# A change to a kernel

A Trainium2 kernel in raw Bass. Each change is traced through the code before it is run; then its result is given, and at the end why.

## The inputs

From the reference program:

~~~python
D_MODEL = 1024
BATCH = 1
SEQ = 512
DEPTH = 2
N_META = 16
BLOCK_Q = 128
MIX_WIDTH = D_MODEL // 2
V_HEAD_DIM = 64
MLA_HEADS = MIX_WIDTH // V_HEAD_DIM
QK_NOPE_DIM = 64
QK_ROPE_DIM = 32
QK_HEAD_DIM = QK_NOPE_DIM + QK_ROPE_DIM
Q_LORA_RANK = 3 * D_MODEL // 8
KV_LORA_RANK = D_MODEL // 4
ROPE_BASE = 10000.0
CONV_WIDTH = MIX_WIDTH
CONV_K = 3
S5_WIDTH = MIX_WIDTH
S5_GROUP = 16
S5_GROUPS = S5_WIDTH // S5_GROUP
S5_STATE = 64
N_BRANCH = 3
D_FF = 128 * ((8 * D_MODEL // 3 + 127) // 128)
ALPHA = (2.0 * DEPTH) ** 0.25
BETA = (8.0 * DEPTH) ** -0.25
LN_EPS = 1e-5
RMS_EPS = 1e-6
IN_SPLITS = (Q_LORA_RANK, KV_LORA_RANK, QK_ROPE_DIM, CONV_WIDTH, CONV_WIDTH, CONV_WIDTH, S5_WIDTH, N_BRANCH * D_MODEL)
D_IN = sum(IN_SPLITS)
kernel_name = "hybrid_mla_shortconv_s5_deepnorm_macaron"
~~~

The reference program's inputs, by name, type and shape:

~~~text
x: float32 [1, 512, 1024]
meta: float32 [16, 1024]
ffn1_w_gate: float32 [2, 1024, 2816]
ffn1_w_up: float32 [2, 1024, 2816]
ffn1_w_down: float32 [2, 2816, 1024]
ln1_g: float32 [2, 1024]
ln1_b: float32 [2, 1024]
w_in: float32 [2, 1024, 5792]
mla_q_norm_g: float32 [2, 384]
mla_w_uq: float32 [2, 384, 768]
mla_kv_norm_g: float32 [2, 256]
mla_w_ukv: float32 [2, 256, 1024]
mla_w_o: float32 [2, 512, 1024]
conv_w: float32 [2, 3, 512]
conv_b: float32 [2, 512]
conv_w_out: float32 [2, 512, 1024]
s5_a_re: float32 [2, 32, 64]
s5_a_im: float32 [2, 32, 64]
s5_log_dt: float32 [2, 32]
s5_b_re: float32 [2, 32, 64, 16]
s5_b_im: float32 [2, 32, 64, 16]
s5_c_re: float32 [2, 32, 16, 64]
s5_c_im: float32 [2, 32, 16, 64]
s5_d: float32 [2, 32, 16]
s5_w_glu: float32 [2, 512, 512]
s5_b_glu: float32 [2, 512]
s5_w_out: float32 [2, 512, 1024]
w_o: float32 [2, 1024, 1024]
ln2_g: float32 [2, 1024]
ln2_b: float32 [2, 1024]
ffn2_w_gate: float32 [2, 1024, 2816]
ffn2_w_up: float32 [2, 1024, 2816]
ffn2_w_down: float32 [2, 2816, 1024]
ln3_g: float32 [2, 1024]
ln3_b: float32 [2, 1024]
~~~

## The kernel

This version passes the check below. Parts that the changes do not touch are left out, as marked.

~~~python
import numpy as np
import concourse.bass as bass
from concourse import mybir
from contextlib import ExitStack
P = 128
D_MODEL, SEQ, DEPTH, N_META = 1024, 512, 2, 16
L = SEQ + N_META
HALF = L // 2
TB = 3
SUM_AT = 272
MIX = D_MODEL // 2
HEADS, NOPE, ROPE, VDIM = 8, 64, 32, 64
# ... lines 13 to 19 left out
KD, NF, MT = D_MODEL // P, D_FF // P, MIX // P
# ... lines 21 to 24 left out
KT = [(i * P, min(P, L - i * P)) for i in range((L + P - 1) // P)]
NQ = len(KT)
EDGE = KT[-1][1]
QT = [(0, EDGE)] + [(EDGE + i * P, P) for i in range(NQ - 1)]
EDGE_AT = 400
# ... lines 30 to 46 left out
WHOLE = KD // 2
FFN_TAKES = (len(PARTS) - 1) * KD + WHOLE
TAKES = 2 * FFN_TAKES + WHOLE
HALF_BANK = [(0, 2, 1, 3), (0, 2, 0, 2)]
# ... lines 51 to 58 left out
B_HEAD = B_GLU + MT
B_MERGE = B_HEAD + 4 * HEADS
# ... lines 61 to 65 left out
GROUPS_AT, UNIT_AT, DOWN_AT, UNITS, F2_COLS = {}, {}, [], [], []
for part, (f0, nf) in enumerate(PARTS):
    for q in range(nf // 2):
        GROUPS_AT[part, q] = len(F2_COLS)
# ... lines 70 to 116 left out
PC_QG, PC_KG = 48, 51
# ... lines 118 to 134 left out
def stream(l):
    return OWN if l == DEPTH - 1 else EVERY
# ... lines 137 to 142 left out
    def done(self, ins):
        ins.then_inc(self.sem, 1)
        self.n += 1
        self.wait()
    def wait(self):
        at = self.base + self.n
# ... lines 149 to 159 left out
def build(nc, t):
# ... lines 161 to 164 left out
    with ctx:
# ... lines 166 to 178 left out
        xh, _ = new("x_hi", [P, KD, L], f32r)
        xhf = xh.bitcast(f32)
        xl, o = new("x_lo", [P, KD, L], f32r)
        xlf = xl.bitcast(f32)
# ... lines 183 to 214 left out
        small, _ = new("softmax_cols", [P, 4, 2 * NQ])
# ... lines 216 to 255 left out
        V = at("v", [P, NQ, HEADS * VDIM], f32, U(36))
        PT = at("probs_T", [P, NQ, L], f32, U(41))
# ... lines 258 to 260 left out
        vb = at("v_head", [P, 2, NQ, VDIM], f32, stat_off + 3 * UNIT)
# ... lines 262 to 285 left out
        ps = ctx.enter_context(nc.psum_tensor("ps", [P, 8, 512], f32))
        apart = lambda k, sp=EVERY: ps[:, 2 * k:2 * k + 2, 0:sp.half]
        def pair(k, sp=EVERY):
            if sp.one_bank:
                return ps[:, 2 * k, :].rearrange("p (h t) -> p h t", h=2)
            return apart(k, sp)
# ... lines 292 to 294 left out
            return 2 + i % 2
        def beside_pair(i, b):
            return 3 - i % 2
        def q_pair(i, b):
            return 3 if (i, b) == (0, 0) else own_pair(i, 0) if b else own_pair(i - 1, 1)
        def k_pair(i):
            return 1 if i == 0 else beside_pair(i - 1, 1)
# ... lines 302 to 308 stand in the diff
        w_loaded = [sem(f"w_loaded{s}") for s in range(RAW)]
        w_rounded, w_split, chunk_done = sem("w_rounded"), sem("w_split"), sem("chunk_done")
        const_in, out_written = sem("const_in"), sem("out_written")
        x_ready = [sem("x_ready_a"), sem("x_ready_b")]
        z_half = [sem("z_half_a"), sem("z_half_b")]
        half_done, ln_dev, ln_root = sem("half_done"), sem("ln_dev"), sem("ln_root")
        ln_out = [sem("ln_out_a"), sem("ln_out_b")]
# ... lines 316 to 318 left out
        dve_step, passed = sem("dve_step"), sem("passed")
# ... lines 320 to 322 left out
        ln_mean, ln_var, ln_scaled, ln_hi = sem("ln_mean"), sem("ln_var"), sem("ln_scaled"), sem("ln_hi")
# ... lines 324 to 344 left out
        s_done, nb_ready, p_exp, p_ready, t_done, pt_done, pv_done, o_done = (
            sem("s_done"), sem("nb_ready"), sem("p_exp"), sem("p_ready"), sem("t_done"), sem("pt_done"),
            sem("pv_done"), sem("o_done"))
        gate_sig, merge_mul, mix_rest, mix_hi_done, mix_done = (sem("gate_sig"), sem("merge_mul"), sem("mix_rest_done"),
# ... lines 349 to 355 left out
        def wait_apart(eng, s, value):
            eng.wait_ge(s, value)
            eng.sem_inc(passed, 1)
        def loop(eng, start, end):
            eng.sem_inc(passed, 1)
            return eng.Fori(start, end)
# ... lines 362 to 366 left out
        def _(sp):
# ... lines 368 to 371 left out
            def rows(w, l, r0, nk, c0, nm):
                return w[ds(l, 1), r0:r0 + nk * P, ds(c0, nm)].rearrange("a (k p) m -> p (a k) m", p=P)
# ... lines 374 to 395 left out
            def ffn(l, b0, wg, wu, wd):
                for (f0, nf), at_ in zip(PARTS, PART_AT):
                    bu, bd = b0 + at_, b0 + at_ + 2 * nf
# ... lines 399 to 402 left out
                    with sp.Fori(0, KD // 2) as i:
                        for d in range(2):
                            load(l, bd + d, i * 2, nf * P, rows(wd, l, f0 * P, nf, (i * 2 + d) * P, P), nf)
            def ffn_crossed(l, b0, wg, wu, wd):
                def load_pair(n):
# ... lines 408 to 411 left out
                    else:
                        wait_apart(sp, w_split, l * CH + b0 + UNIT_AT[UNITS[n - 2]] + (FORMS + RAW))
# ... lines 414 to 416 left out
                for part, (f0, nf) in enumerate(PARTS):
                    for q in range(nf // 2):
                        c = b0 + GROUPS_AT[part, q]
# ... lines 420 to 478 left out
        def _(pool):
            def split(l, c, it_chunks=0):
# ... lines 481 to 483 left out
            def ffn(l, b0):
                for part, ((f0, nf), at_) in enumerate(zip(PARTS, PART_AT)):
                    with pool.Fori(1 if part == 0 else 0, nf // 2) as i:
                        for n in range(4):
                            split(l, b0 + at_ + n, i * 4)
                    with pool.Fori(0, KD // 4) as i:
                        for n in range(4):
                            split(l, b0 + at_ + 2 * nf + n, i * 4)
# ... lines 492 to 497 left out
            def norm(l, which, c0):
# ... lines 499 to 503 left out
                def rests(h):
                    cols = norm_span(at_).halves[h]
                    for k in range(KD):
                        pool.wait_ge(ln_hi, (at_ * 2 + h) * KD + (k + 1))
                        pool.wait_ge(ln_out[h], at_ * KD + (k + 1))
                        pool.tensor_tensor(xl[:, k, cols], z[:, k, cols], xhf[:, k, cols],
                                           ALU.subtract).then_inc(x_ready[h], 1)
                split(l, c0)
                split(l, c0 + 1)
                rests(0)
                split(l, c0 + 2)
                root(l, which, 1)
                split(l, c0 + 3)
                rests(1)
            pool.sem_inc(w_split, RAW)
            for c in range(SLOTS):
                split(0, c)
            for l in range(DEPTH):
                ffn(l, B_FFN1)
                norm(l, 0, B_M1)
                for c in range(B_M1 + SLOTS, B_HEAD):
                    split(l, c)
                for b0 in (B_HEAD, B_MERGE):
                    with pool.Fori(0, 4) as i:
                        for n in range(8):
                            split(l, b0 + n, i * 8)
                for c in range(B_WO, B_FFN2):
                    split(l, c)
                norm(l, 1, B_FFN2)
                for c in range(B_FFN2 + SLOTS, CH):
                    split(l, c)
                norm(l, 2, CH)
        @block.tensor
        def _(pe):
# ... lines 538 to 543 left out
            def rounded(l, c, it_chunks=0):
                pe.wait_ge(w_rounded, l * CH + it_chunks + (c + 1))
# ... lines 546 to 549 left out
            def product(out, c, k0, hi, lo, n_tiles, first, last, m=P, at=0, split=None, halves=(0, 1), behind=(),
                        sp=EVERY):
                for n, (w, x) in enumerate(((w_hi, hi), (w_hi, lo), (w_lo, hi))):
                    if 0 < n <= len(behind):
                        behind[n - 1]()
                    if n == 2 and split is not None:
                        split_ready(*split)
                    for k in range(n_tiles):
                        wk = held(w, c, (at + k) * m, (at + k + 1) * m)
                        for dst, tokens in columns(out[0:m], sp, halves):
                            ins = nc.tensor.matmul(dst, wk, x[:, k0 + k, tokens],
                                                   start=first and k == 0 and n == 0,
                                                   stop=last and k == n_tiles - 1 and n == 2)
                return ins
            def by_tiles(l, outs, c, hi, lo, ready, n0, nk=KD, halves=(0, 1), free=(), at_tile=None, then=None,
                         sp=EVERY, rests_last=False):
                for k in range(nk):
                    if k == at_tile:
                        then()
                    for j, out in enumerate(outs):
                        if k == 0:
                            rounded(l, c + j)
# ... lines 572 to 586 left out
                    for k in range(nk):
                        for dst, tokens in columns(out, sp, halves):
                            nc.tensor.matmul(dst, held(w_lo, c + j, k * P, (k + 1) * P),
                                             hi[:, k, tokens], start=False, stop=k == nk - 1)
            def first_products(l, c, x0, n):
                sp = norm_span(n)
                by_tiles(l, [pair(0, sp), pair(1, sp)], c, xh, xl, x_ready[0], x0, halves=(0,), sp=sp,
# ... lines 594 to 601 stand in the diff
                for j in (2, 3):
                    product(pair(j, sp), c + j, 0, xh, xl, KD, True, True, halves=(1,), sp=sp).then_inc(chunk_done, 1)
            def sum_over_features(src, out, sp=EVERY, by=ones):
                for h in range(2):
                    ins = nc.tensor.matmul(out[:, h], by[:], src[:, sp.halves[h]], start=True, stop=True)
                return ins
            def layer_norm_first(l, which):
# ... lines 609 to 613 left out
            def layer_norm_sums(n, h):
                pe.wait_ge(ln_sums, n * 3 + (h + 3))
                sp = norm_span(n)
                for src, bank in ((stat[:, 1], 4 + h), (stat[:, 2], 6 + h)):
                    for j in range(sp.blocks):
                        t0 = sp.halves[h].start + j * sp.tok
                        ins = nc.tensor.matmul(ps[0:sp.tok, bank, SUM_AT + j:SUM_AT + j + 1], src[:, t0:t0 + sp.tok],
                                               ones[:, 0:1], start=True, stop=True)
                    ins.then_inc(ln_stat, 1)
            def spread(n, h, src, bank):
                sp = norm_span(n)
                for j in range(sp.blocks):
                    ins = nc.tensor.transpose(ps[:, bank, j * sp.tok:(j + 1) * sp.tok],
                                              src[0:sp.tok, h, j:j + 1].to_broadcast([sp.tok, P]), ident[0:sp.tok, 0:sp.tok])
                ins.then_inc(ln_wide, 1)
            def spread_mean(n, h):
                pe.wait_ge(const_in, 16 * 5)
                pe.wait_ge(ln_mean, n * 2 + (h + 1))
                spread(n, h, tok_mean, 4 + h)
            def spread_root(n, h):
                pe.wait_ge(ln_root, n * 2 + (h + 1))
                spread(n, h, tok_root, 6 + h)
            def last_tiles(l, which, c, hi, lo, nk):
# ... lines 637 to 639 left out
                for h in range(2):
                    for d in range(WHOLE, KD):
                        if h == 0:
                            rounded(l, c + d)
# ... lines 644 to 646 left out
                        bank = HALF_BANK[h][d - WHOLE]
                        for p, (w, x) in enumerate(((w_hi, hi), (w_hi, lo), (w_lo, hi))):
                            if p == 2 and h == 0:
                                split_ready(l, c + d)
                            if p == 1 and h == 1 and d == WHOLE + 1:
                                spread_mean(n, 0)
                            for k in range(nk):
                                ins = nc.tensor.matmul(ps[:, bank, 0:sp.half], held(w, c + d, k * P, (k + 1) * P),
# ... lines 655 to 659 left out
                        if h == 1 and d == WHOLE + 1:
                            spread_root(n, 0)
            def crossed(l, unit, banks, free):
                c, g, sp = B_FFN2 + UNIT_AT[unit], l * N_CROSS + UNITS.index(unit), stream(l)
# ... lines 664 to 666 left out
                own = lambda k, cols: [v[:, k, cols] for v in (xh, xl)]
                def form(n, bank, xs, start):
                    rounded(l, c + n)
                    for i, (w, x) in enumerate(((w_hi, xs[0]), (w_hi, xs[1]), (w_lo, xs[0]))):
                        if i == 2:
                            split_ready(l, c + n)
                        for k in range(KD // 2):
                            ins = nc.tensor.matmul(ps[:, banks + bank, 0:sp.half], held(w, c + n, k * P, (k + 1) * P), x[:, k],
# ... lines 675 to 695 left out
            def crossed_group(l, part, q, a, t0):
                sp = stream(l)
                after_regular = (part, q) == (0, 1)
                def up(j):
                    k = B_FFN2 + GROUPS_AT[part, q] + ups_at(part, q)[j]
# ... lines 701 to 704 left out
                    rounded(l, k)
                    product(pair(2 + j, sp), k, 0, xh, xl, KD, True, True, split=(l, k), sp=sp).then_inc(chunk_done, 1)
# ... lines 707 to 720 left out
            def gate_up(l, bu, n0, t0, part, nf):
                if part:
                    pe.wait_ge(z_taken, t0 + 1)
                with loop(pe, 1 if part == 0 else 0, nf // 2) as i:
                    for j in range(2):
# ... lines 726 to 728 left out
                        product(pair(2 * j), c, 0, xh, xl, KD, True, True, split=(l, c, i * 4)).then_inc(chunk_done, 1)
# ... lines 730 to 732 left out
                        product(pair(2 * j + 1), c + 1, 0, xh, xl, KD, True, True, split=(l, c + 1, i * 4)).then_inc(chunk_done, 1)
            def ffn(l, b0, w):
                x0 = l * 24 + w * 16
                sp = stream(l) if w else EVERY
                for part, ((f0, nf), at_) in enumerate(zip(PARTS, PART_AT)):
                    bu, bd = b0 + at_, b0 + (DOWN_AT[part] if w else at_ + 2 * nf)
# ... lines 739 to 750 left out
                    def down(d, at_loop, hid, shift=False):
                        c = bd + d
                        pe.wait_ge(z_taken, t0 + at_loop + (d + 1))
                        if hid:
# ... lines 755 to 762 left out
                            product(pair(d % 2, sp), c, nf - 1, gh, gl, 1, False, True, at=nf - 1, sp=sp).then_inc(chunk_done, 1)
                        else:
                            rounded(l, c, at_loop)
                            product(pair(d % 2, sp), c, 0, gh, gl, nf, True, True, split=(l, c, at_loop), sp=sp).then_inc(chunk_done, 1)
# ... lines 767 to 792 left out
            def m1(l):
                pe.wait_ge(m1_taken, l * (N_M1 - 1) + SLOTS)
                first_products(l, B_M1, l * 24 + 8, l * 3)
                for n in range(SLOTS, N_M1):
# ... lines 797 to 803 left out
                    product(pair(n % 4), c, 0, xh, xl, KD, True, True, split=(l, c)).then_inc(chunk_done, 1)
# ... lines 805 to 822 left out
            def conv(l):
                for n in range(3 * MT):
# ... lines 825 to 836 left out
                    product(pair(CONV_PAIR[n]), c, 0, xh, xl, KD, True, True, split=(l, c)).then_inc(chunk_done, 1)
# ... lines 838 to 876 left out
            def glu(l):
                by_tiles(l, [pair(MT - 1 - m) for m in range(MT - 1)], B_GLU, yh, yl, y_split, l * MT, nk=MT,
                         free=[(v_taken, l * NQ + 2), (v_taken, l * NQ + 4)])
                c = B_GLU + MT - 1
                rounded(l, c)
                pe.wait_ge(v_taken, l * NQ + NQ)
                product(pair(0), c, 0, yh, yl, MT, True, True, split=(l, c)).then_inc(chunk_done, 1)
            def values(l):
# ... lines 885 to 887 left out
                for k in range(2):
                    c = B_V + k
                    split_ready(l, c)
                    for i in range(NQ):
# ... lines 892 to 899 left out
                pe.wait_ge(v_done, l * NQ + NQ)
                pe.sem_inc(chunk_done, 1)
            def heads(l):
                def make_q(i, b):
# ... lines 904 to 906 left out
                    product(pair(q_pair(i, b)), c, 0, cqh, cql, 3, True, True).then_inc(chunk_done, 1)
                def make_k(i):
# ... lines 909 to 911 left out
                    product(pair(k_pair(i)), c, 0, kvh3, kvl3, 2, True, True).then_inc(chunk_done, 1)
                def gate(i, b, part, k_there=True):
                    c = B_HEAD + 2 if b == 0 else B_HEAD + 5 + part
                    if part == 0 or b == 1:
                        rounded(l, c, i * 8)
                    if part == 0 and b == 0 and k_there:
                        pe.wait_ge(k_copied, l * HEADS + i * 2 + 2)
                    ins = product(pair(own_pair(i, b), stream(l)), c, 4 * part, xh, xl, 4, part == 0, part == 1,
                                  at=4 * part if b == 0 else 0, sp=stream(l),
                                  split=(l, c, i * 8) if part == 0 or b == 1 else None)
                    if part == 1 or b == 1:
                        ins.then_inc(chunk_done, 1)
                def branch(i, b, part):
# ... lines 925 to 928 left out
                    return product(pair(beside_pair(i, b), stream(l)), c, 2 * part, zh, zl, 2, part == 0, part == 1, at=2 * part,
                                   sp=stream(l))
                def scores(h0, b, j):
                    q0, nq = QT[j]
                    if j == 0:
                        pe.wait_ge(q_ready, h0 + (b + 1))
                        pe.wait_ge(q_copied, h0 + (b + 1))
                        pe.wait_ge(k_copied, h0 + (b + 1))
                    if j < NQ - 1:
# ... lines 938 to 944 left out
                def transposes(h0, b, j):
                    q0, nq = QT[j]
                    buf = (NQ * b + j) % 2
                    wait_apart(pe, p_ready, (h0 + b) * NQ + (j + 1))
                    wait_apart(pe, pt_done, (h0 + b) * NQ + (j + 1))
# ... lines 950 to 953 left out
                def values_ready(h0, b, tiles, last):
                    wait_apart(pe, pt_done, (h0 + b) * NQ + (tiles + 2))
                    wait_apart(pe, vb_done, h0 + (b + 1))
                    if b == 0:
                        pe.wait_ge(conv_mul, h0 + 1)
                    elif last:
                        pe.wait_ge(conv_sig, h0 + (b + 1))
                    else:
                        pe.wait_ge(q_copied, h0 + (b + 2))
                        pe.wait_ge(q_ready, h0 + (b + 2))
                both = [(k, part) for k in range(NQ) for part in range(2) if KT[k][0] < PV_AT[part + 1]]
                def values_sum(i, h0, b, blocks):
                    for k, part in blocks:
                        k0, nk = KT[k]
                        first, end = PV_AT[part:part + 2]
                        q0 = max(k0, first)
                        stop = k == NQ - 1 or KT[k + 1][0] >= end
# ... lines 971 to 976 left out
                def head(i, b, i_next, last=False, first=False):
                    h0, n0, n = l * HEADS + i * 2, l * HEADS + i_next * 2, 1 - b
                    if first:
                        gate(i, b, 1)
                    else:
                        gate(i, b, 0)
                    transposes(h0, b, 0)
                    scores(h0, b, 2)
                    transposes(h0, b, 1)
                    scores(h0, b, 3)
                    if not first:
                        gate(i, b, 1)
                        transposes(h0, b, 2)
                    branch(i, b, 0)
                    if first:
                        transposes(h0, b, 2)
                    transposes(h0, b, 3)
                    scores(h0, b, 4)
                    branch(i, b, 1).then_inc(chunk_done, 1)
# ... lines 996 to 1004 stand in the diff
                    if n == 0:
                        make_k(i_next)
                        values_ready(h0, b, NQ, last)
                        values_sum(i, h0, b, both)
                    else:
                        values_ready(h0, b, NQ - 1, last)
                        values_sum(i, h0, b, both[:1])
                        wait_apart(pe, pt_done, (h0 + b) * NQ + (NQ + 2))
                        values_sum(i, h0, b, both[1:])
# ... lines 1014 to 1019 left out
                gate(0, 0, 0, k_there=False)
                pe.wait_ge(glu_sig, l * MT + MT)
                pe.wait_ge(kr_set, l + 1)
                scores(l * HEADS, 0, 0)
                scores(l * HEADS, 0, 1)
                pe.wait_ge(k_copied, l * HEADS + 2)
                head(0, 0, 0, first=True)
                head(0, 1, 1)
                for i in range(1, HEADS // 2 - 1):
                    head(i, 0, i)
# ... lines 1030 to 1051 stand in the diff
            def w_o(l):
                pe.wait_ge(merge_mul, l * 2 * KD + (2 * KD + 1))
                by_tiles(l, [pair(0, stream(l)), pair(1, stream(l))], B_WO, mh, ml, mix_done, l * KD, sp=stream(l))
                layer_norm_first(l, 1)
                for d in range(2, WHOLE):
                    c = B_WO + d
                    rounded(l, c)
                    pe.wait_ge(z_taken, takes_at(l, 1, 0) + (d + 1))
                    product(pair(d % 2, stream(l)), c, 0, mh, ml, KD, True, True, split=(l, c), sp=stream(l)).then_inc(chunk_done, 1)
# ... lines 1061 to 1076 left out
            spread_mean(3 * DEPTH - 1, 1)
            spread_root(3 * DEPTH - 1, 1)
        @block.scalar
        def _(act):
            def ACTV(out, in_, f=ACT.Copy, **kw):
                return nc.scalar.activation(out, in_, f, **kw)
            def round_ahead(l, c, per4=0, i=None, times=1):
                c += AHEAD
                if l == DEPTH - 1 and c >= CH:
                    return
                if isinstance(i, int):
                    c, i = c + i * per4 * SLOTS, None
                n = max(COLS[c % CH], COLS[(c + (times - 1) * per4 * SLOTS) % CH])
                if c >= CH:
                    l, c = l + 1, c - CH
                assert FREE_AFTER[l * CH + c] == l * CH + c - SLOTS
                v, free = (l * len(REGULAR) + ORDER[c]) // RAW + 1, l * CH + (c + 1)
                if i is not None:
                    v, free = v + i * (per4 * SLOTS // RAW), free + i * (per4 * SLOTS)
                act.wait_ge(chunk_done, free)
                act.wait_ge(w_loaded[raw_of(c)], v * 16)
                ACTV(held(w_hi, c, 0, n), w_raw[:, raw_of(c), 0:n]).then_inc(w_rounded, 1)
            def round_at(l, c):
                for n in ROUND_AT.get(l * CH + c, ()):
                    k, wait = n - l * CH, FREE_AFTER[n] + 1 + SLOTS
                    assert k < CH
                    act.wait_ge(chunk_done, wait)
                    if k not in IS_FORM:
                        act.wait_ge(w_loaded[raw_of(k)], ((l * len(REGULAR) + ORDER[k]) // RAW + 1) * 16)
                        src = w_raw[:, raw_of(k), 0:COLS[k]]
                    else:
                        g, f = IS_FORM[k]
                        g += l * N_CROSS
                        act.wait_ge(pair_loaded[g % 2], (g // 2 + 1) * 32)
                        if f in SUM_FORM:
                            act.wait_ge(sum_made, 4 * g + (SUM_FORM.index(f) + 1))
                        src = form_of(l, k)
                    ACTV(held(w_hi, k), src).then_inc(w_rounded, 1)
            def square(l, which, k, h=None):
                n = l * 3 + which
                sp = norm_span(n)
                cols = sp.all if h is None else sp.halves[h]
                if h is None:
                    act.wait_ge(ln_dev, n + 1)
                    act.wait_ge(z_taken, takes_at(l, which, (len(PARTS) - 1) * (which != 1)) + (k + 3))
                else:
                    act.wait_ge(z_half[h], n * 4 + (k - 3) + 4 * h)
                if k == 0:
                    ins = ACTV(apart(3, sp), two(z[:, k, cols]), ACT.Square)
                else:
                    ins = ACTV(stat[:, 3 + k % 2, cols], z[:, k, cols], ACT.Square)
                ins.then_inc(ln_square, 1)
            def norm_tile(l, which, k, h):
# ... lines 1130 to 1135 left out
                if h == 0:
                    ACTV(xh[:, k, sp.halves[0]], ps[:, 1 + 2 * (k % 2), 0:sp.half], ACT.Identity,
# ... lines 1138 to 1143 left out
                ACTV(xh[:, k, sp.halves[1]], z[:, k, sp.halves[1]]).then_inc(ln_hi, 1)
# ... lines 1145 to 1150 left out
            def layer_norm(l, which, bd):
                round_ahead(l, bd)
                for d in range(1, WHOLE + 1):
                    round_ahead(l, bd + d)
                    square(l, which, d - 1)
                for k in range(4, KD):
                    square(l, which, k, 0)
                square(l, which, 4, 1)
                round_ahead(l, bd + 5)
                square(l, which, 5, 1)
                round_ahead(l, bd + 6)
# ... lines 1162 to 1170 stand in the diff
                sp = stream(l) if w else EVERY
                def gate(part, i, j, ahead=True):
                    (f0, nf), bu = PARTS[part], b0 + PART_AT[part]
                    c = bu + 2 * j
                    if ahead:
                        round_ahead(l, c, 1, i, nf // 2)
# ... lines 1177 to 1183 left out
                    round_ahead(l, c + 1, 1, i, nf // 2)
                gate(0, 0, 0, ahead=False)
# ... lines 1186 to 1188 left out
                gate(0, 0, 1)
# ... lines 1190 to 1195 left out
                for part, ((f0, nf), at_) in enumerate(zip(PARTS, PART_AT)):
                    bd = b0 + at_ + 2 * nf
                    with act.Fori(1 if part == 0 else 0, nf // 2) as i:
                        for j in range(2):
                            gate(part, i, j)
                    if w == 0 and part == 1:
                        for d in range(KD):
                            round_ahead(l, bd + d)
                            take_turned(l, d)
                    elif part < len(PARTS) - 1:
                        with act.Fori(0, KD // 4) as i:
                            for d in range(4):
                                round_ahead(l, bd + d, 1, i, KD // 4)
                    else:
                        layer_norm(l, 2 * w, bd)
            def ffn_crossed(l, b0):
                sp = stream(l)
# ... lines 1213 to 1234 left out
                def unit(part, q, what):
                    at_ = (part, q, what)
                    n = UNITS.index(at_)
                    c, g = b0 + UNIT_AT[at_], l * N_CROSS + n
# ... lines 1239 to 1243 left out
                    if part == 0:
                        for k in range(-forms_at(part, q), 2):
                            round_at(l, c + k)
                        keep()
                        for k in range(2, FORMS):
                            round_at(l, c + k)
# ... lines 1250 to 1256 left out
                    round_at(l, c)
                    copy_block(n + 1, 1)
                    round_at(l, c + 1)
                    if what:
                        keep()
                    round_at(l, c + 2)
                    copy_block(n + 1, 2)
                    for k in range(3, FORMS):
                        round_at(l, c + k)
                    if what == 0:
                        act.wait_ge(crossed_step, 5 * g + 5)
                for part, (f0, nf) in enumerate(PARTS):
                    for q in range(nf // 2):
                        c = b0 + GROUPS_AT[part, q]
                        if (part, q) == (0, 0):
                            round_turned(0)
                            round_turned(1)
# ... lines 1274 to 1282 stand in the diff
                            continue
                        unit(part, q, 0)
                        silu(2 * q, apart(0, sp), 1.0)
                        silu(2 * q + 1, apart(1, sp), -1.0)
                        if part:
                            unit(part, q, 1)
                        else:
                            for k in range(forms_at(part, q) + FORMS, FORMS + 2):
                                round_at(l, c + k)
                    if part:
                        round_hidden(part, nf - 2)
                    bd = b0 + DOWN_AT[part]
                    if part < len(PARTS) - 1:
                        for d in range(KD):
                            round_at(l, bd + d)
                layer_norm(l, 2, bd)
# ... lines 1299 to 1310 left out
            act.sem_inc(gate_sig, 2)
# ... lines 1312 to 1321 left out
            for c in range(2):
                round_ahead(0, c - AHEAD)
# ... lines 1324 to 1326 left out
            for c in range(2, SLOTS):
                round_ahead(0, c - AHEAD)
            for l in range(DEPTH):
# ... lines 1330 to 1337 left out
                for n in range(N_M1):
# ... lines 1339 to 1347 left out
                    if n:
                        round_ahead(l, c)
# ... lines 1350 to 1364 left out
                for n in range(3 * MT):
                    round_ahead(l, B_CONV + n)
# ... lines 1367 to 1376 left out
                for k in range(2):
                    round_ahead(l, B_V + k)
                for k in range(NQ):
                    act.wait_ge(v_done, l * NQ + (k + 1))
                    ACTV(V[:, k], ps[:, V_BANK[k], :]).then_inc(v_taken, 1)
                for m in range(MT):
# ... lines 1383 to 1386 left out
                    round_ahead(l, B_GLU + m)
# ... lines 1388 to 1400 left out
                def take_gate(i, b):
                    act.wait_ge(chunk_done, done_at(l, B_HEAD + 4 * b + 2) + i * 8)
                    act.wait_ge(conv_mul, l * HEADS + i * 2 + b)
                    ACTV(two(stat[:, 0, stream(l).all]), pair(own_pair(i, b), stream(l)), ACT.Tanh,
                         scale=0.5).then_inc(conv_sig, 1)
                def exps(i, b, j):
# ... lines 1407 to 1413 left out
                    ACTV(dst, src, ACT.Exp, scale=QKD ** -0.5, bias=small[0:nq, 1, col:col + 1],
                         accum_out=small[0:nq, 2, col:col + 1]).then_inc(p_exp, 1)
                def copy_t(i, b, j):
                    n, bank = (l * HEADS + i * 2 + b) * NQ + (j + 3), 2 + (NQ * b + j) % 2
# ... lines 1418 to 1430 left out
                def head(i, b, i_next, swapped=None, first=False):
# ... lines 1432 to 1437 left out
                    round_ahead(l, c, 2, i)
# ... lines 1439 to 1441 left out
                    if first:
                        act.wait_ge(glu_out, l * MT + MT)
                        act.wait_ge(v_taken, l * NQ + NQ)
# ... lines 1445 to 1447 left out
                    round_ahead(l, c + 1, 2, i)
# ... lines 1449 to 1454 left out
                    if i_next is not None:
# ... lines 1456 to 1458 left out
                        round_ahead(l, B_HEAD + 4 * (1 - b), 2, i_next)
                        if swapped is not None:
                            act.wait_ge(w_swapped, swapped)
                        round_ahead(l, B_HEAD + 4 * (1 - b) + 1, 2, i_next)
# ... lines 1463 to 1465 left out
                round_ahead(l, B_HEAD)
# ... lines 1467 to 1469 left out
                round_ahead(l, B_HEAD + 1)
# ... lines 1471 to 1475 left out
                with act.Fori(0, KD // 2) as i:
                    for n in range(4):
                        c = B_MERGE + 2 * n
                        round_ahead(l, c, 2, i, KD // 2)
                        act.wait_ge(chunk_done, done_at(l, c) + i * 8)
                        act.wait_ge(merge_mul, l * 2 * KD + i * 4 + (n + 1))
                        ACTV(two(stat[:, n % 2, stream(l).all]), pair(2 * (n % 2), stream(l)), ACT.Tanh, scale=0.5).then_inc(gate_sig, 1)
                        round_ahead(l, c + 1, 2, i, KD // 2)
# ... lines 1484 to 1486 left out
        def _(dve):
            tt, ts, stt = nc.vector.tensor_tensor, nc.vector.tensor_scalar, nc.vector.scalar_tensor_tensor
            MUL, ADD, SUB = ALU.mult, ALU.add, ALU.subtract
            def follow(ins, s, value):
                ins.then_inc(s, 1)
                dve.wait_ge(s, value)
            def split_tile(st, hi, lo, rest, after=None):
                st.done(ts(hi, rest, 1.0, None, MUL))
                return tt(lo, rest, hi.bitcast(f32), SUB)
            def layer_norm(l, which, st, scale, bd):
# ... lines 1497 to 1499 left out
                def take(k):
                    dve.wait_ge(chunk_done, done_at(l, bd + k))
                    ins = stt(two(z[:, k, sp.all]), pair(k % 2, sp), scale, two(z[:, k, sp.all]), MUL, ADD)
                    follow(ins, z_taken, t0 + (k + 3))
                def add_tile(k):
                    st.done(tt(apart(2, sp), apart(2, sp), two(z[:, k, sp.all]), ADD))
                def add_square(k, square):
                    dve.wait_ge(ln_square, n * 12 + square)
                    st.done(tt(apart(3, sp), apart(3, sp), two(stat[:, 3 + k % 2, sp.all]), ADD))
                def take_half(k, h):
                    if h == 0:
                        dve.wait_ge(half_done, n * 4 + (k - 3))
                    else:
                        dve.wait_ge(chunk_done, done_at(l, bd + k))
                    cols = sp.halves[h]
                    ins = stt(z[:, k, cols], ps[:, HALF_BANK[h][k - WHOLE], 0:sp.half], scale, z[:, k, cols], MUL, ADD)
                    follow(ins, z_half[h], n * 4 + (k - 3) + 4 * h)
                    total = ps[:, 4 + h, 0:sp.half]
                    st.done(tt(total if k < KD - 1 else stat[:, 1, cols], total, z[:, k, cols], ADD))
                def add_half_square(k, h, square):
                    cols, total = sp.halves[h], ps[:, 6 + h, 0:sp.half]
                    dve.wait_ge(ln_square, n * 12 + square)
# ... lines 1522 to 1528 left out
                st.done(ts(apart(3, sp), apart(2, sp), 1.0 / (2 * P), None, MUL))
                for k in range(KD):
                    ins = tt(two(z[:, k, sp.all]), two(z[:, k, sp.all]), apart(3, sp), SUB)
                follow(ins, ln_dev, n + 1)
                if which != 1:
                    take(0)
                st.done(ts(apart(2, sp), two(z[:, 0, sp.all]), 1.0, None, MUL))
# ... lines 1536 to 1546 left out
                    take_half(k, 0)
                add_half_square(KD - 1, 0, KD).then_inc(ln_sums, 1)
                take_half(WHOLE, 1)
                def tail(h):
                    cols = sp.halves[h]
                    mean, root = ps[:, 4 + h, 0:sp.half], ps[:, 6 + h, 0:sp.half]
                    scaled = lambda k: z[:, k, cols] if h else ps[:, 1 + 2 * (k % 2), 0:sp.half]
# ... lines 1554 to 1561 stand in the diff
                    dve.wait_ge(ln_wide, n * 4 + (2 * h + 3))
                    dev = lambda k: tt(z[:, k, cols], z[:, k, cols], mean, SUB)
                    dev(0)
                    dev(1)
                    st.done(dev(2))
                    if h == 0:
                        st.done(add_half_square(4, 1, 9))
# ... lines 1569 to 1571 left out
                    for k in range(KD + 1):
                        if k < KD:
# ... lines 1574 to 1578 left out
                            stt(scaled(k), z[:, k, cols], par[:, col:col + 1], root, MUL, MUL).then_inc(ln_scaled, 1)
# ... lines 1580 to 1590 left out
            def split_hidden(f, up, sp, st):
                gate, hi, hi_read, lo = (two(v[:, f, sp.all]) for v in (glf, gh, ghf, gl))
                st.done(tt(up, gate, up, MUL))
                st.done(ts(hi, up, 1.0, None, MUL))
                tt(lo, up, hi_read, SUB).then_inc(hid_done, 1)
            def ffn(l, b0, w, st):
                sp = stream(l) if w else EVERY
                for part, ((f0, nf), at_) in enumerate(zip(PARTS, PART_AT)):
                    bu, bd = b0 + at_, b0 + at_ + 2 * nf
# ... lines 1600 to 1610 left out
                    for d in range(KD):
                        dve.wait_ge(chunk_done, done_at(l, bd + d))
                        ins = stt(two(z[:, d, sp.all]), pair(d % 2, sp), 0.5 / ALPHA, two(z[:, d, sp.all]), MUL, ADD)
                        follow(ins, z_taken, t0 + (d + 3))
# ... lines 1615 to 1618 left out
                layer_norm(l, 2 * w, st, 0.5 / ALPHA, b0 + PART_AT[-1] + 2 * PARTS[-1][1])
            def ffn_crossed(l, b0, st):
                sp, n = stream(l), l * 3 + 1
# ... lines 1622 to 1624 left out
                def turn_inputs():
# ... lines 1626 to 1628 left out
                    follow(tt(raw[:, 0], b11, b12, SUB), turned_made, l * 4 + 1)
                    follow(tt(raw[:, 1], raw[:, 0], b22, ADD), turned_made, l * 4 + 2)
                    follow(tt(raw[:, 2], b22, b12, SUB), turned_made, l * 4 + 3)
                    follow(tt(raw[:, 3], raw[:, 1], b21, SUB), turned_made, l * 4 + 4)
                def turned_rest(k):
                    dve.wait_ge(turned_hi_done, l * 4 + (k + 1))
                    stt(rest[:, k], raw[:, k], -1.0 if k == 1 else 1.0, top_[:, k], MUL, SUB).then_inc(turned_ready, 1)
                def add_weights(m, which=range(4)):
# ... lines 1637 to 1640 left out
                    for k in which:
                        before = m - 1 if k == 0 else m - 2
                        if before >= 0:
                            dve.wait_ge(w_split, l * CH + b0 + UNIT_AT[UNITS[before]] + (SUM_FORM[k] + 1 + RAW))
# ... lines 1645 to 1648 left out
                        follow(tt(s[k], a, b, ADD), sum_made, 4 * g + (k + 1))
                def hidden(part, f, c_up, up):
                    dve.wait_ge(silu_done, (l * 2 + 1) * NF + PARTS[part][0] + f + 3)
                    dve.wait_ge(chunk_done, done_at(l, c_up))
                    split_hidden(f, pair(up, sp), sp, st)
                def combine(at_, steps=range(5)):
                    c, g, what = b0 + UNIT_AT[at_], l * N_CROSS + UNITS.index(at_), at_[2]
                    bank = lambda k: ps[:, 4 * what + k, 0:sp.half]
                    own, u2, u3 = (v[:, 0:sp.half] for v in (kept, *part_sum))
                    dve.wait_ge(first_kept, g + 1)
                    for k in steps:
                        out, a, b, form = ((u2, own, bank(3), 2), (u3, u2, bank(2), 3), (bank(3), u3, bank(1), 3),
                                           (bank(2), u2, bank(2), 5), (bank(1), u2, bank(1), 6))[k]
                        dve.wait_ge(chunk_done, done_at(l, c + form))
                        follow(tt(out, a, b, ADD), crossed_step, 5 * g + (k + 1))
                def make_hidden(part, f):
                    n0 = PARTS[part][0] + f
                    for j in range(2):
                        dve.wait_ge(silu_done, (l * 2 + 1) * NF + n0 + (j + 3))
                        up = apart(2 + j, sp)
                        stt(up, up, (1.0, -1.0)[j], two(glf[:, f + j, sp.all]), MUL, MUL).then_inc(hid_made, 1)
# ... lines 1670 to 1674 left out
                for part, (f0, nf) in enumerate(PARTS):
                    bd = b0 + DOWN_AT[part]
                    t0 = takes_at(l, 2, part)
                    for q in range(nf // 2):
                        c, f = b0 + GROUPS_AT[part, q], 2 * q
                        if (part, q) == (0, 0):
                            turn_inputs()
                            turned_rest(0)
                            add_weights(0, (0, 1))
                            turned_rest(1)
                            hidden(part, 0, c + 1, 1)
                            add_weights(0, (2,))
# ... lines 1687 to 1697 stand in the diff
                            continue
                        if q:
                            make_hidden(part, f - 2)
                            rest_hidden(part, f - 2)
                        add_weights(m + 1, (0,))
                        combine(gate, (0, 1, 2))
                        add_weights(m + 1, (1, 2))
                        combine(gate, (3,))
                        add_weights(m + 1, (3,))
                        combine(gate, (4,))
                        up_unit = (part, q, 1)
                        if f < nf - 2:
                            add_weights(m + 2, (0, 1))
                            combine(up_unit, range(3))
                            add_weights(m + 2, (2,))
                            combine(up_unit, (3,))
                            add_weights(m + 2, (3,))
                            combine(up_unit, (4,))
# ... lines 1716 to 1718 left out
                        combine(up_unit)
# ... lines 1720 to 1725 left out
                    for d in range(KD):
                        dve.wait_ge(chunk_done, done_at(l, bd + d))
                        ins = stt(two(z[:, d, sp.all]), pair(d % 2, sp), 0.5 / ALPHA, two(z[:, d, sp.all]), MUL, ADD)
                        follow(ins, z_taken, t0 + (d + 3))
                layer_norm(l, 2, st, 0.5 / ALPHA, bd)
# ... lines 1731 to 1747 left out
            def s5_angles(l, st):
# ... lines 1749 to 1752 left out
                st.done(ts(q(5), q(4), TWO_PI_INV, ROUND, MUL, ADD))
                st.done(ts(q(5), q(5), ROUND, None, SUB))
                for c in (PI_A, PI_B, PI_C):
                    st.done(stt(q(4), q(5), -c, q(4), MUL, ADD))
                ts(q(4), q(4), SIN_MAX, -SIN_MAX, ALU.min, ALU.max).then_inc(trig_in, 1)
            def s5_turn(l, st):
# ... lines 1759 to 1761 left out
                st.done(ts(q(7), q(7), -2.0, 1.0, MUL, ADD))
# ... lines 1763 to 1765 left out
                for k in range(3):
# ... lines 1767 to 1772 left out
                    st.done(ts(im, q(10), 2.0, None, MUL))
                    mag = up
            def s5_coefficients(l, st):
# ... lines 1776 to 1779 left out
                st.done(ts(q(8), q(8), -0.5, 1.5, MUL, ADD))
# ... lines 1781 to 1786 left out
                st.done(ts(q(8), s5lam[:, 0], -1.0, None, ADD))
# ... lines 1788 to 1795 left out
                st.done(ts(q(11), q(8), 1.0, None, MUL))
# ... lines 1797 to 1935 left out
            def latent_tiles(l, n, st):
                src, hi, lo, k1, col = ((cqf, cqh, cql, 3, PC_QG), (kvf, kvh3, kvl3, 2, PC_KG))[n]
                for k in range(k1):
# ... lines 1939 to 1941 left out
                    stt(lo[:, k], src[:, k], g, hi[:, k].bitcast(f32), MUL, SUB).then_inc(lat_ready, 1)
# ... lines 1943 to 1960 left out
            def heads(l, st):
# ... lines 1962 to 1967 left out
                def row_max(i, b, j):
                    q0, nq = QT[j]
                    col = NQ * b + j
                    dve.wait_ge(s_done, at_head(i, b) * NQ + (j + 1))
# ... lines 1972 to 1979 left out
                def normalise(i, b, j):
                    q0, nq = QT[j]
                    col, buf = NQ * b + j, (NQ * b + j) % 2
                    dve.wait_ge(p_exp, at_head(i, b) * NQ + (j + 1))
# ... lines 1984 to 1987 left out
                def take_branch(i, b):
# ... lines 1989 to 1992 left out
                    stt(dst, two(stat[:, 0, sp.all]), 1.0, pair(beside_pair(i, b), sp), ADD, MUL).then_inc(conv_mul, 1)
# ... lines 1994 to 2029 left out
            def merge(l, st):
                sp = stream(l)
                with loop(dve, 0, KD // 2) as i:
                    st.enter(i, 6)
                    for b in range(2):
                        k = ds(i * 2 + b, 1)
                        flat = lambda ap: ap[:, k, sp.all].rearrange("p a t -> p (a t)")
                        for r in range(2):
                            n = 2 * b + r
                            dve.wait_ge(gate_sig, l * 2 * KD + i * 4 + (n + 3))
                            dve.wait_ge(chunk_done, done_at(l, B_MERGE + 2 * n + 1) + i * 8)
# ... lines 2041 to 2056 left out
            ts(ones_hi[:], ones[:], 1.0, None, MUL).then_inc(ones_set, 1)
            dve.wait_ge(table_set, 1)
            for h in range(2):
                for k in range(KD):
# ... lines 2061 to 2064 left out
                    ts(xh[:, k, HALVES[h]], z[:, k, HALVES[h]], 1.0, None, MUL).then_inc(first_hi, 1)
                    dve.wait_ge(first_hi, h * KD + k + 1)
                    tt(xl[:, k, HALVES[h]], z[:, k, HALVES[h]], xhf[:, k, HALVES[h]], SUB).then_inc(x_ready[h], 1)
# ... lines 2068 to 2149 left out
~~~

## The check

Each version is built for the chip and then run in the instruction-level simulator with its race detector on. The run must end, and the outputs must be finite and agree with the reference within bounds. A version can fail by a data race, a semaphore race, a deadlock, NaN or inf, wrong values, a read of memory that it has not written, or a refusal by the build. The simulator fills memory that was never written with NaN and refuses most reads of bytes that still belong to an earlier tile.

## Change 1, to the kernel above

~~~diff
--- before.py
+++ after.py
@@ -302,7 +302,7 @@
         def o_bank(i, b, part):
             return 2 * (own_pair(i, b) if b else beside_pair(i, b)) + part
         def edge(b, j):
-            bank, c0 = (1, EDGE_AT) if j == NQ - 1 else (2 + (NQ * b + j) % 2, j * P)
+            bank, c0 = (3 - (NQ * b + j) % 2, EDGE_AT) if j == NQ - 1 else (2 + (NQ * b + j) % 2, j * P)
             return ps[0:EDGE, bank, c0:c0 + min(QT[j][1], 32)]
         def sem(name):
             return ctx.enter_context(nc.semaphore(name))
@@ -594,8 +594,10 @@
                          free=[(z_half[1], n * 4 + (7 + j)) for j in range(2)], at_tile=KD - 2,
                          then=lambda: layer_norm_sums(n, 1) if n >= 0 else None, rests_last=n < 0)
                 rounded(l, c + 2)
-                spreads = [lambda: spread_mean(n, 1), lambda: spread_root(n, 1)] if n >= 0 else []
+                spreads = [lambda: spread_mean(n, 1)] if n >= 0 else []
                 product(pair(2, sp), c + 2, 0, xh, xl, KD, True, True, split=(l, c + 2), halves=(0,), sp=sp, behind=spreads)
+                if n >= 0:
+                    spread_root(n, 1)
                 rounded(l, c + 3)
                 product(pair(3, sp), c + 3, 0, xh, xl, KD, True, True, split=(l, c + 3), halves=(0,), sp=sp)
                 by_tiles(l, [pair(0, sp), pair(1, sp)], c, xh, xl, x_ready[1], x0, halves=(1,), sp=sp)
@@ -996,9 +998,13 @@
                     if last:
                         values_ready(h0, b, NQ - 1, last)
                         values_sum(i, h0, b, [at_ for at_ in both if at_[1] == 0])
+                        wait_apart(pe, p_exp, (h0 + b) * NQ + NQ)
+                        merge_gate(l, 0, 0, 0, 1)
                         transposes(h0, b, 4)
+                        merge_gate(l, 0, 0, 1, 3)
                         values_ready(h0, b, NQ, last)
                         values_sum(i, h0, b, [at_ for at_ in both if at_[1] == 1])
+                        merge_gate(l, 0, 0, 3, KD)
                         return
                     make_q(i_next, n)
                     transposes(h0, b, 4)
@@ -1030,22 +1036,29 @@
                     head(i, 1, i + 1)
                 head(HEADS // 2 - 1, 0, HEADS // 2 - 1)
                 head(HEADS // 2 - 1, 1, 0, last=True)
+            def merge_gate(l, i, n, k0, k1):
+                c, sp = B_MERGE + 2 * n, stream(l)
+                if k0 == 0:
+                    rounded(l, c, i * 8)
+                    pe.wait_ge(gate_sig, l * 2 * KD + i * 4 + (n + 1))
+                ins = product(pair(2 * (n % 2), sp), c, k0, xh, xl, k1 - k0, k0 == 0, k1 == KD, at=k0,
+                              split=(l, c, i * 8) if k0 == 0 else None, sp=sp)
+                if k1 == KD:
+                    ins.then_inc(chunk_done, 1)
             def merge(l):
-                with loop(pe, 0, KD // 2) as i:
+                for i in range(KD // 2):
                     for b in range(2):
                         for r, (yhi, ylo) in enumerate(((sh, sl), (oh, ol))):
                             n = 2 * b + r
                             c = B_MERGE + 2 * n
-                            rounded(l, c, i * 8)
-                            pe.wait_ge(gate_sig, l * 2 * KD + i * 4 + (n + 1))
                             if n == 1:
                                 pe.wait_ge(o_done, l * HEADS + HEADS)
                                 pe.wait_ge(conv_mul, l * HEADS + HEADS)
-                            product(pair(2 * (n % 2), stream(l)), c, 0, xh, xl, KD, True, True, split=(l, c, i * 8),
-                                    sp=stream(l)).then_inc(chunk_done, 1)
+                            if i or n:
+                                merge_gate(l, i, n, 0, KD)
                             rounded(l, c + 1, i * 8)
                             pe.wait_ge(merge_mul, l * 2 * KD + i * 4 + (n + 1))
-                            if b == 0:
+                            if i == 0 and b == 0:
                                 pe.wait_ge((s_split, o_split)[r], l * MT + MT)
                             product(pair(2 * (n % 2) + 1, stream(l)), c + 1, 0, yhi, ylo, MT, True, True, split=(l, c + 1, i * 8),
                                     sp=stream(l)).then_inc(chunk_done, 1)
@@ -1162,9 +1175,10 @@
                 for k in range(KD):
                     norm_tile(l, which, k, 0)
                     norm_out(l, which, k)
-                    if k in (1, 3):
-                        round_ahead(l, bd + {1: 7, 3: 8}[k])
-                        square(l, which, {1: 6, 3: 7}[k], 1)
+                    if k in (2, 4):
+                        square(l, which, {2: 6, 4: 7}[k], 1)
+                    if k in (5, 7):
+                        round_ahead(l, bd + {5: 7, 7: 8}[k])
                 for k in range(KD):
                     norm_tile(l, which, k, 1)
             def ffn(l, b0, w):
@@ -1274,9 +1288,9 @@
                             act.wait_ge(chunk_done, done_at(l, c))
                             silu(0, pair(0, sp), 1.0)
                             round_at(l, c + 1)
-                            round_at(l, c + 2)
                             act.wait_ge(chunk_done, done_at(l, c + 2))
                             silu(1, pair(2, sp), 1.0)
+                            round_at(l, c + 2)
                             round_turned(2)
                             round_turned(3)
                             round_at(l, c + 3)
@@ -1554,8 +1568,8 @@
                     sums, squares = (ps[0:sp.tok, b + h, SUM_AT:SUM_AT + sp.blocks] for b in (4, 6))
                     m_, v_, t_ = (v[0:sp.tok, h, 0:sp.blocks] for v in (tok_mean, tok_root, tok_tmp))
                     dve.wait_ge(ln_stat, n * 5 + (4 + 2 * h))
-                    follow(ts(m_, sums, 1.0 / D_MODEL, None, MUL), ln_mean, n * 2 + (h + 1))
-                    st.done(tt(t_, m_, m_, MUL))
+                    st.done(ts(m_, sums, 1.0 / D_MODEL, None, MUL))
+                    follow(stt(t_, sums, 1.0 / D_MODEL, m_, MUL, MUL), ln_mean, n * 2 + (h + 1))
                     dve.wait_ge(ln_stat, n * 5 + (5 + 2 * h))
                     st.done(stt(v_, squares, 1.0 / D_MODEL, t_, MUL, SUB))
                     ts(v_, v_, LN_EPS / ALPHA ** 2, None, ADD).then_inc(ln_var, 1)
@@ -1687,11 +1701,13 @@
                             turned_rest(2)
                             add_weights(0, (3,))
                             turned_rest(3)
-                            hidden(part, 1, c + 3, 3)
                             continue
                         gate, m = (part, q, 0), UNITS.index((part, q, 0))
                         if part == 0:
-                            combine(gate)
+                            combine(gate, range(3))
+                            if q == 1:
+                                hidden(part, 1, b0 + GROUPS_AT[0, 0] + 3, 3)
+                            combine(gate, (3, 4))
                             add_weights(m + 1)
                             hidden(part, f, c + ups_at(part, q)[0], 2)
                             hidden(part, f + 1, c + ups_at(part, q)[1], 3)
~~~

### Trace

1. The diff, hunk by hunk.
- H1: `edge` for j = 4 moves from bank 1 to bank `3 - (NQ*b+4) % 2`, columns from 400.
- H2: `spread_root(n, 1)` (bank 7) moves from inside the `pair(2)` product to after it.
- H3: the last head gains a `p_exp` wait and three `merge_gate(l, 0, 0, ...)` pieces into `pair(0)`.
- H4: `merge_gate` is new; `merge` is unrolled; the `s_split`/`o_split` wait is limited to i = 0.
- H5: ScalarE squares 6, 7 of half 1 move to k = 2, 4; `round_ahead(bd+7)`, `(bd+8)` to k = 5, 7.
- H6: `round_at(l, c + 2)` moves behind `act.wait_ge(chunk_done, done_at(l, c + 2))` and `silu(1)`.
- H7: `ln_mean` is raised by a new `stt` that reads `sums` in PSUM.
- H8: `hidden(part, 1, c + 3, 3)` moves into group q = 1, between pieces of `combine`.

2. H1. NQ = 5, EDGE = 16. For b = 0, j = 4 the bank is 3 − 0 = 3; for b = 1 it is 3 − 1 = 2. `copy_t` uses bank `2 + (NQ*b+j) % 2`: for b = 0 that is 2 at j = 4 and 3 at j = 3. So the edge block shares the bank of tile j = 3, at columns 400 to 432, above that tile's edge at 384 to 416? The ranges overlap in 400 to 416 when tile 3 writes an edge. Does ScalarE still read tile 3? `transposes` waits `pt_done >= (h0+b)*NQ + (j+1)`; `copy_t` numbers its copy `j + 3`, so with an offset of 2 the wait for j = 4 (value 5) covers copy j = 2 only. Which tiles use `edge`, and the extra waits, stand in lines 950 to 953 and 1418 to 1430, left out. Open.

3. H2. In `first_products`, chunk c+2 goes to `pair(2)` half 0, bank 4; `spread_root(n, 1)` writes bank 7 after `pe.wait_ge(ln_root, n*2+2)`. It still precedes the half-1 work that waits on `x_ready[1]`. The `ln_wide` increments keep the order mean, root, so the counts are unchanged.

4. H3 and H4, counts. For i = 0, n = 0 `merge` skips `merge_gate`, and the head raises `chunk_done` once at `k1 == KD`. The pieces cover k = 0, 1 to 2, 3 to 7, with `start` only at k0 = 0 and `stop` only at k1 = 8. Between them PE writes bank 2 (transposes, b = 1) and `o_bank(3, 1, 1)` = 2·`own_pair` + 1, where the printed return `2 + i % 2` gives 3, bank 7. No first matmul lands in banks 0 or 1 inside the group, as far as printed. The order of `chunk_done` is branch, then merge chunk 0, as before.

5. H3, liveness and banks. `rounded(l, B_MERGE)` needs a ScalarE round issued by `round_ahead` with `c += AHEAD`; its place against `copy_t(.., 4)` is in lines left out. `gate_sig >= l*16 + 1` is met by `act.sem_inc(gate_sig, 2)` for l = 0. The `p_exp` value 5(h0+1) + 5 is the last exp of the head, which orders the write to `pair(0)` after the score reads. The `s_split`/`o_split` wait at i = 0 is held for later i because the PE passes it first.

6. H5. `round_ahead(bd+7)` now comes after `norm_tile` k = 5 of half 0. It rounds chunk bd + 7 + AHEAD, a chunk of the next stage. `first_products` waits for `rounded(l, c + j)` only after `last_tiles`; the VectorE waits on `ln_square` for squares 6, 7 are in lines left out. No cycle shows in the printed lines.

7. H6, what `round_at(l, c + 2)` releases. It rounds every n in `ROUND_AT[l*CH + c + 2]`, after `act.wait_ge(chunk_done, FREE_AFTER[n] + 1 + SLOTS)`. In `round_ahead`, with `FREE_AFTER = c − SLOTS` after the shift, the wait is `l*CH + c_shifted + 1`. Pool starts `w_split` at RAW, and `chunk_done` plainly carries an offset of SLOTS in this formula: the wait means chunk c_shifted − SLOTS is done. With SLOTS = 4 (four `split` calls in `norm`), a chunk n rounded by `round_ahead` reuses the slot of n − 4. The opening loop `round_ahead(0, c - AHEAD)` shows rounding runs AHEAD chunks in front of the call index.

8. H6, the cycle question. Does `done_at(l, c + 2)` depend on a round held in `ROUND_AT[c+2]`? In the merge loop `round_ahead(l, c, ...)` comes before `act.wait_ge(chunk_done, done_at(l, c))`. In `layer_norm`, `norm` on Pool splits the four chunks c0 to c0+3 of the next stage, and `first_products` consumes those four: `rounded(l, c + 2)`, `rounded(l, c + 3)`. The ScalarE `layer_norm` rounds up to `bd + 8 + AHEAD`, with bd + 8 = B_FFN2, so it covers chunks up to B_FFN2 + AHEAD; `ffn` calls `gate(0, 0, 0, ahead=False)` for that reason, and `round_at(l, c + 1)` continues. In `first_products` chunks 2 and 3 finish last: `for j in (2, 3): product(..., halves=(1,)).then_inc(chunk_done, 1)`, after `rounded(l, c + 3)` was passed.

9. H6, with numbers for AHEAD. If AHEAD = 3, chunk c+3 was rounded in `layer_norm`, `round_at(c+1)` rounds c+4 (needs chunk c done) and `round_at(c+2)` rounds c+5 and c+6 (needs c+1 done). If AHEAD = 2, `round_at(c+1)` rounds c+3, and `round_at(c+2)` rounds c+4. In both cases chunk c+3 is rounded before the moved line. AHEAD = 1 would close a cycle; then bd+7 would round only B_FFN2, and H5 places `round_ahead(bd+7)` late. AHEAD itself is left out; the move only delays later chunks.

10. H7. The `stt` has one PSUM input, `sums`, and one SBUF input, `m_`: legal on VectorE. `st.done` waits for the `ts` before `m_` is read. `spread_mean` overwrites bank 4 + h after `ln_mean`, now raised by the last read of `sums`. t_ = (sums/1024)·m_ equals m_².

11. H8. `hidden(0, 1, ..., 3)` reads and writes `pair(3)`, banks 6 and 7, now after `combine(gate, range(3))` of unit (0, 1, 0). That unit has what = 0, banks 0 to 3, so the gate unit leaves pair 3 alone, but does it need `pair(2)`-side or `hid_done` progress? `combine` steps wait `done_at(l, c + 2)` and `done_at(l, c + 3)`, forms of the unit. PE's `crossed_group` has `after_regular = (part, q) == (0, 1)`; if its waits in lines 675 to 720 ask for `hid_done` of hidden 1 before those forms, the two engines wait on each other. The group then writes `pair(2 + j)`; `up(1)` overwrites pair 3, and its wait is in lines 701 to 704, left out. `hid_done` order stays 0, 1, 2, 3, so a count wait there still names hidden 1. Where the ups come relative to form 3 (`forms_at`, `ups_at`) is not printed.

12. Weighing. No printed line gives a fault certain on every schedule. Possible ones, in order of meeting: the edge block sharing the bank of tile 3 (step 2), a cycle through the early `rounded(l, B_MERGE)` (step 5), a cycle or overwrite at pair 3 (step 11). The riskiest new access fully in view is the write into `pair(0)` in the last head, closed by `wait_apart(pe, p_exp, (h0 + b) * NQ + NQ)`. The forecast is a pass, with a bank conflict or deadlock as the main alternatives.

Verdict before the run: it passes the check (chance of passing: 57 in 100).

### Result

The version passed the check. It also gave the right result on a Trainium2 chip.

## Why change 1 passed

A near version failed with a data race:

~~~text
PsumBankConflict: PSUM bank conflict (core 0): PE WRITE(ps) and the earlier DVE READ(ps) both use PSUM bank 4, partitions 0-31, and nothing orders them: the earlier instruction is DVE instruction #353 and engine PE is only synchronized with DVE instructions through #352.
[cut]
~~~

From that version to this one:

~~~diff
--- before.py
+++ after.py
@@ -1569,6 +1569,6 @@
                     m_, v_, t_ = (v[0:sp.tok, h, 0:sp.blocks] for v in (tok_mean, tok_root, tok_tmp))
                     dve.wait_ge(ln_stat, n * 5 + (4 + 2 * h))
-                    follow(ts(m_, sums, 1.0 / D_MODEL, None, MUL), ln_mean, n * 2 + (h + 1))
-                    st.done(stt(t_, sums, 1.0 / D_MODEL, m_, MUL, MUL))
+                    st.done(ts(m_, sums, 1.0 / D_MODEL, None, MUL))
+                    follow(stt(t_, sums, 1.0 / D_MODEL, m_, MUL, MUL), ln_mean, n * 2 + (h + 1))
                     dve.wait_ge(ln_stat, n * 5 + (5 + 2 * h))
                     st.done(stt(v_, squares, 1.0 / D_MODEL, t_, MUL, SUB))
~~~

The near version breaks in the layer-norm tail. The change swaps `tt(t_, m_, m_, MUL)`, which touches only SBUF, for `stt(t_, sums, 1.0 / D_MODEL, m_, MUL, MUL)`, a second VectorE read of `sums` in PSUM bank 4 + h. PE's `spread_mean` waits `ln_mean >= n * 2 + (h + 1)` and then transposes into `ps[:, 4 + h, ...]`, the same bank. The columns differ (`sums` starts at `SUM_AT` = 272, the spread at column 0), but the Trainium skill, "PSUM — Partial Sum Buffer", says two engines in one bank × quadrant collide even on disjoint columns. So `ln_mean` must come no earlier than the last read of `sums`, and `follow(stt(...), ln_mean, n * 2 + (h + 1))` does that.

The near version raised `ln_mean` from the `ts` and left the `stt` behind it. The message fits: a PE write and a DVE read in bank 4, partitions 0-31, with PE synchronized through #352 and the read at #353. Only these two lines differ, and the `stt` is the one read that loses its order against PE, so these are the `ts` and the `stt` for h = 0, against the `spread_mean` transpose. The kernel before the change was safe with `ln_mean` on the `ts`, because that was its only read of `sums`. The near version's effect on a chip: not run.

The trace in hindsight. Step 10 decided it: `ln_mean` is "raised by the last read of `sums`", so `spread_mean` cannot meet it in bank 4 + h. Step 12 named the `pair(0)` write as the riskiest; the near run points at step 10's read. Step 4 gave only bank 2 for the last transposes: that is the bank of the moved edge block, while `copy_t` takes tile j = 4 of b = 1 from bank 2 + 9 % 2 = 3; neither bank belongs to `pair(0)`, so its conclusion stands. Steps 2, 5, 6, 9 and 11 rested on left-out lines; steps 4 and 7 guessed that `2 + i % 2` belongs to `own_pair` and that SLOTS = 4. The pass settles the three open doubts for this run: no conflict at the edge block's bank, no cycle through the early `rounded(l, B_MERGE)`, no cycle or overwrite at pair 3.

To carry over. When a change adds a VectorE read of a PSUM bank × quadrant after the instruction that releases PE to write that bank × quadrant, check that what PE waits for also covers the last reader, for example by moving the releasing semaphore to the last reader or to a later VectorE compute instruction, even where the columns are disjoint.
